# A change to a kernel

A Trainium2 kernel in raw Bass. Each change is traced through the code before it is run; then its result is given, and at the end why.

## The inputs

From the reference program:

~~~python
D_MODEL = 1024
BATCH = 1
SEQ = 512
DEPTH = 1
GRID_W = 64
CTX_LEN = 256
RMS_EPS = 1e-6
D_MIX = 2 * D_MODEL
HEAD_DIM = 64
SSD_WIDTH = D_MIX // 2
SSD_HEADS = SSD_WIDTH // HEAD_DIM
SSD_GROUPS = 4
SSD_HPG = SSD_HEADS // SSD_GROUPS
SSD_STATE = 128
SSD_CONV = 5
SSD_CHUNK = 128
SSD_CONV_DIM = SSD_WIDTH + 2 * SSD_GROUPS * SSD_STATE
HY_WIDTH = D_MIX - SSD_WIDTH
HY_HEADS = HY_WIDTH // HEAD_DIM
HY_ORDER = 2
HY_SHORT = 3
HY_EMB = 33
HY_BANDS = (HY_EMB - 1) // 2
HY_HIDDEN = 64
HY_TARGET = 1e-2
HY_FAST_DECAY = 0.3
HY_SLOW_DECAY = 1.5
HY_MAX_DECAY = math.log(HY_TARGET) / HY_FAST_DECAY
HY_MIN_DECAY = math.log(HY_TARGET) / HY_SLOW_DECAY
PEER_HEADS = 8
PEER_KEYS = 128
PEER_EXPERTS = PEER_KEYS * PEER_KEYS
PEER_TOPK = 16
PEER_DKEY = 256
PEER_BLOCK = 128
OFF_XBC = SSD_WIDTH
OFF_DT = OFF_XBC + SSD_CONV_DIM
OFF_HY = OFF_DT + 2 * SSD_HEADS
D_IN_PROJ = OFF_HY + (HY_ORDER + 1) * HY_WIDTH
DEPTH_2 = 2
ROPE_THETA = 10000.0
Q_BLOCK = 128
MLA_HEADS = 8
def setup_inputs(seed=0):
    out = dict(first_inputs(seed))
    for name, value in second_inputs(seed + 1).items():
        if name != "x":
            out[name + "_2"] = value
    return out
def setup_inputs(seed=0):
    import zlib
    import numpy as np
    out = dict(_drawn_inputs(seed))
    spreads = {}
    factors = {'ctx': 3.095,
     'norm1': 2.821,
     'ssd_conv_b': 3.69,
     'ssd_d': 8.0,
     'ssd_norm': 4.584,
     'hy_b1': 3.011,
     'hy_norm': 4.807,
     'final_norm': 2.749,
     'ctx_2': 3.59,
     'b_mod_2': 8.0,
     'ln1_g_2': 11.782,
     'ln1_b_2': 12.63,
     'ln2_g_2': 11.363,
     'ln2_b_2': 13.233,
     'ffn_conv_b_2': 38.386,
     'mla_q_norm_2': 8.0,
     'mla_w_qb_2': 7.876,
     'mla_kv_norm_2': 8.0,
     'mla_w_kvb_2': 2.805,
     'swa_sink_2': 64.0,
     'diff_lam_q1_2': 2.905,
     'diff_lam_k1_2': 5.572,
     'diff_lam_q2_2': 8.0,
     'diff_lam_k2_2': 8.0,
     'diff_subln_g_2': 64.0}
    for name, (base, spread) in spreads.items():
        noise = np.random.default_rng([zlib.crc32(name.encode()), seed]).standard_normal(out[name].shape)
        drawn = base * np.exp(spread * noise) if base else spread * noise
        out[name] = jnp.asarray(drawn.astype(out[name].dtype))
    for name, factor in factors.items():
        out[name] = (out[name] * factor).astype(out[name].dtype)
    return out
~~~

## The kernel

This version passes the check below. Parts that the changes do not touch are left out, as marked.

~~~python
import math
from contextlib import ExitStack
import numpy as np
import concourse.bass as bass
from concourse import mybir
F = mybir.dt.float32
FR = mybir.dt.float32r
U32 = mybir.dt.uint32
ALU = mybir.AluOpType
AF = mybir.ActivationFunctionType
AX = mybir.AxisListType.X
EPS = 1e-6
# ... lines 13 to 17 left out
SQ = ["ident", "ones", "le", "ge", "gt", "lt", "m256", "m1024", "m64", "m128", "iota", "r96", "r128",
      "bandlo", "bandhi"]
VECS = [("norm1", 8), ("convw", 80), ("convb", 16), ("ssd_norm", 8), ("hyw", 72), ("hyb", 24), ("hbias", 16),
        ("hy_norm", 8), ("norm2", 8), ("final_norm", 8), ("bmod", 48), ("dtb", 1), ("hyb1", 1), ("hyb2", 1),
        ("fr0", 1), ("fr1", 1), ("ln1g", 16), ("ln1b", 16), ("ln2g", 16), ("ln2b", 16), ("fcw", 132),
        ("fcb", 44), ("bmod2", 96), ("qn", 2), ("kvn", 1), ("subln", 1), ("c1", 16),
# ... lines 24 to 26 left out
def v3(ap, b):
    return ap.rearrange("p (a b) -> p a b", b=b)
def v4(ap, b, c):
    return ap.rearrange("p (a b c) -> p a b c", b=b, c=c)
def bc(ap, axis, shape):
    return ap.unsqueeze(axis).to_broadcast(shape)
# ... lines 33 to 35 left out
    def up(self, *name):
        self.n += 1
        if name:
            self.name(*name)
        return self.sem, 1
    def name(self, *name):
        assert name not in self.names, name
        self.names[name] = self.n
    def at(self, *name):
        return self.sem, 1 if self.table is None else self.table[name]
    def now(self):
        return self.sem, self.n
# ... lines 48 to 50 left out
    def up(self):
        self.n += 16
        return self.sem, 16
    def at(self, nth=1):
# ... lines 55 to 69 left out
class Blank:
    def then_inc(self, sem, n):
        return self
    def op(self, *a, **k):
        return self
    wait_ge = matmul = transpose = activation = copy = mul = square = op
# ... lines 76 to 79 left out
        self.nc, self.size, self.offset, self.at, self.names = nc, size, offset, 0, {}
    def take(self, name, n, dtype=F):
        self.at += -self.at % 8
        a, self.at = self.at, self.at + n
        assert self.at <= self.size, (name, self.at, self.size)
        key = f"{name}_{a}_{n}"
        if key not in self.names:
            self.names[key] = self.nc.alloc_sbuf_tensor_at(key, [128, n], dtype, offset=self.offset + 4 * a)
        return self.names[key][:, :]
# ... lines 89 to 92 left out
        self.ap, self.table, self.use, self.user, self.prev, self.ends, self.at = ap, table, {}, [None] * 8, {}, {}, {}
    def take(self, name, n=1, among=(0, 1, 2, 3, 4, 5, 6, 7)):
        i = self.at.get(among, 0)
        i += -i % n
        if i + n > len(among):
            i = 0
        self.at[among] = (i + n) % len(among)
        ids = among[i:i + n]
        assert ids[-1] - ids[0] == n - 1 and name not in self.use, name
        self.use[name] = ids
        self.prev[name] = [self.user[b] for b in ids]
        for b in ids:
            self.user[b] = name
        return self.of(name)
    def of(self, name):
        ids = self.use[name]
        return self.ap[:, 512 * ids[0]:512 * (ids[-1] + 1)]
# ... lines 110 to 113 left out
    def over(self, name, *counts):
        self.ends.setdefault(name, []).extend(counts)
# ... lines 116 to 120 left out
    def of(self, name, cols=None):
        i = self.place[name]
        s, w, parts = i % self.n, self.order[i][2], self.order[i][3]
        return self.ap[0:parts, 1024 * s:1024 * s + w]
# ... lines 125 to 127 left out
    def over(self, name, *counts):
        assert name not in self.ends
        self.ends[name] = counts
# ... lines 131 to 137 left out
class Weights:
# ... lines 139 to 159 left out
    def hi(self, ac, name):
        k = self.k
        for t in self.when[name]:
            ac.wait_ge(k.R.at(t), self.prev[t] and k.P.at("used", self.prev[t]))
            ac.e.copy(self.pair(t)[0], k.R.of(t)).then_inc(*k.A.up("hi", t))
# ... lines 165 to 177 left out
def mm(e, out, w, x, first=True, last=True):
    return e.matmul(out, w, x, start=first, stop=last, skip_group_check=True)
# ... lines 180 to 183 left out
        bank = k.B.take((name, s))
# ... lines 185 to 191 left out
def project_abreast(k, pe, names, x, segs, each, among=(0, 1, 2, 3, 4, 5, 6, 7)):
# ... lines 193 to 197 left out
    for q in range(8):
        qs = slice(128 * q, 128 * q + 128)
# ... lines 200 to 215 left out
def tensor_columns(k, pe, key, sources, n, w, among=(0, 1, 2, 3, 4, 5, 6, 7)):
    bank = k.B.take((key, "col"), 1, among)
    pe.wait_ge(k.B.free((key, "col")))
    for i2, (x, ready) in enumerate(sources):
        for c in range(n):
            pe.wait_ge(ready(c))
            i = mm(pe.e, bank[:, c:c + 1], x[:, 128 * c:128 * c + 128], w, i2 == 0 and c == 0, i2 == len(sources) - 1)
    i.then_inc(*k.P.up(key, "col"))
def tensor_along(k, pe, key, segs, among=(0, 1, 2, 3, 4, 5, 6, 7)):
# ... lines 225 to 227 left out
    for s, (a, b) in enumerate(segs):
        bank = k.B.of((key, "rb", s))
        pe.wait_ge(k.V.at(key, "r"))
        for c in range(a // 128, b // 128):
            i = mm(pe.e, bank[:, 128 * c - a:128 * c - a + 128], k.r8[:, c:c + 1].to_broadcast([128, 128]), k.sq["ident"])
# ... lines 233 to 244 left out
def turn_in(k, e, out, src):
    n = src.shape[0]
    return e.transpose(out, src, k.sq["ident"][0:n, 0:n])
def everyone(k, eng, stage):
    eng.wait_ge(k.P.at("end", stage), k.V.at("end", stage), k.A.at("end", stage), k.G.at("end", stage))
def lay_inproj(k):
    m = k.mem
    m.at = k.base
# ... lines 253 to 265 left out
    m.at = sprev
# ... lines 267 to 270 left out
    m.at = k.rest
    k.f3 = v3(m.take("xin", 4096), 512)
    m.at = k.base
    k.c3 = v3(m.take("cin", 2048), 256)
    m.at = at_xl
    k.sqt, k.rstd1 = [m.take("sq1", 768) for _ in range(2)], m.take("rstd1", 768)
    m.at = at_BT
    k.mrow = m.take("mrow", 2048)
    k.wdt = [m.rounded("wdt", 256) for _ in range(2)]
    m.at = at_small
    k.crow0 = m.take("crow0", 1024)
    k.z3, k.xl3, k.xc3, k.B3, k.C3, k.Bt3 = v3(zT, 512), v3(xl, 1024), v3(xc, 1024), v3(BT, 512), v3(CT, 512), v3(Btok, 512)
    k.Sp = Sprev.rearrange("p (d c n) -> p d c n", d=2, c=4)
    k.xlflat, k.BTflat = xl, BT
    sm = k.small
    k.dtT = Btok[0:32, 0:768]
    k.dtp = [Btok[:, 768 + 192 * i:960 + 192 * i] for i in range(8)]
    k.dt1, k.a1 = sm[:, 1024:1216], sm[:, 1216:1408]
    k.dt, k.a = v3(k.dt1, 32), v3(k.a1, 32)
    k.inputs1 = ((0, 512, k.f3, k.gain_l, k.fh, k.fl), (512, 768, k.c3, k.gain_c, k.ch, k.cl))
# ... lines 291 to 297 stand in the diff
            mm(e, bank[:, 0:n], k.sq["m1024"], k.sqt[j % 2][:, 0:n], j == 0, j == 7).then_inc(*P.up("sq1", s, j))
    banks = [B.take(("mod0", q)) for q in range(4)]
    cond = k.vec["c1"]
    pe.wait_ge(A.at("cond1"))
    for j in range(8):
        for hf in range(2):
# ... lines 304 to 316 stand in the diff
    pe.wait_ge(V.at("f1", 1, 7))
    def turned(j):
        lat = k.sil[j % 3] if j < 8 else k.B3[:, j - 8, :]
        bank = B.take(("xT", j), 2)
        pe.wait_ge(A.at("silu1", j), B.free(("xT", j)))
        for q in range(6):
            src = lat[:, 128 * q:128 * q + 128] if q < 4 else k.sil[j % 3][:, 128 * q:128 * q + 128]
            i = turn_in(k, e, bank[:, 128 * q:128 * q + 128], src)
# ... lines 325 to 327 left out
        bank = B.take(("wdt", s))
# ... lines 329 to 332 left out
    for j in range(16):
        project(k, pe, ("win", 8 + j), k.fx, SEG2 if j < 12 else SEG1)
        if j == 0:
            bank = B.take("dtT")
            pe.wait_ge(V.at("dtin", 1), B.free("dtT"))
            for q in range(6):
                i = turn_in(k, e, bank[:, 32 * q:32 * q + 32], k.dtT[:, 128 * q:128 * q + 128])
            i.then_inc(*P.up("dtT"))
        if j == 6:
            b0, b1 = B.take("ssdE0"), B.take("ssdE1")
            pe.wait_ge(V.at("dt"), B.free("ssdE0"), B.free("ssdE1"))
            for n, mk in enumerate(["le", "ge", "gt", "lt", "ones", "ones"]):
                o = b0[:, 96 * n:96 * n + 96] if n < 5 else b1[:, 0:96]
                i = mm(e, o, k.sq[mk], k.a[:, :, 16 * (n % 2):16 * (n % 2) + 16])
            i.then_inc(*P.up("ssdE"))
        if 1 < j < 14:
            turned(j - 2)
    P.name("end", "inproj")
def vector_inproj(k, dv):
    e, P, V, A, B, R = dv.e, k.P, k.V, k.A, k.B, k.R
    dv.wait_ge(k.consts)
    for s, (lo, hi, src, g, xh, xo) in enumerate(k.inputs1):
        o = k.rstd1[:, lo:hi]
        dv.wait_ge(P.at("sq1", s, 7))
        e.tensor_scalar(o, B.of(("ms1", s))[:, 0:hi - lo], EPS, None, ALU.add).then_inc(*V.up("ms1", s))
        B.over(("ms1", s), V.now())
        dv.wait_ge(A.at("sqrt1", s))
        e.reciprocal(o, o).then_inc(*V.up())
        dv.wait_ge(V.now())
        for j in range(8):
            e.tensor_tensor(src[:, j, :], src[:, j, :], o, ALU.mult).then_inc(*V.up("norm1", s, j))
    m = k.mod1
    dv.wait_ge(P.at("modT"))
    e.tensor_tensor(m[:, 0:16, :], v3(B.of("modT")[:, 0:32], 2), bc(k.vec["bmod"][:, 0:16], 2, [128, 16, 2]),
                    ALU.add).then_inc(*V.up("mod0"))
    B.over("modT", V.now())
    dv.wait_ge(V.now())
    e.scalar_tensor_tensor(out=k.gain_l, in0=m[:, 8:16, 0], scalar=1.0, in1=k.vec["norm1"], op0=ALU.add, op1=ALU.mult).then_inc(*V.up())
    e.scalar_tensor_tensor(out=k.gain_c, in0=m[:, 8:16, 1], scalar=1.0, in1=k.vec["norm1"], op0=ALU.add, op1=ALU.mult).then_inc(*V.up("gain1"))
    for s, (lo, hi, src, g, xh, xo) in enumerate(k.inputs1):
        for j in range(8):
            dv.wait_ge(A.at("f1", s, j))
            e.tensor_tensor(xo[j], src[:, j, :], xh[j].bitcast(F), ALU.subtract).then_inc(*V.up("f1", s, j))
    def step(j):
        w = R.of(("wmod", j))
        dv.wait_ge(R.at(("wmod", j)), A.at("crow0"))
# ... lines 379 to 383 left out
    def turned(j):
        bank = B.of(("xT", j))
        dv.wait_ge(P.at("xT", j))
        if j < 8:
            c0 = slice(128 * j, 128 * j + 128)
            e.tensor_copy(k.xl3[:, :, c0], v3(bank[:, 0:512], 128)).then_inc(*V.up())
            e.tensor_copy(k.xc3[:, :, c0], v3(bank[:, 512:768], 128)).then_inc(*V.up("xT", j))
        else:
            c0 = slice(128 * (j - 8), 128 * (j - 8) + 128)
            e.tensor_copy(k.Bt3[:, :, c0], v3(bank[:, 0:768], 128)).then_inc(*V.up("xT", j))
        B.over(("xT", j), V.now())
    def dt_in():
        for s, (a, b) in enumerate(SEG2):
            dv.wait_ge(P.at("wdt", s))
            e.tensor_scalar(k.dtT[:, a:b], B.of(("wdt", s))[0:32, 0:b - a], k.vec["dtb"][0:32, :], None, ALU.add).then_inc(*V.up("dtin", s))
# ... lines 399 to 406 left out
    def dt_two():
# ... lines 408 to 431 left out
        e.tensor_tensor(v3(a, 32), v3(dt, 32), bc(AA, 1, [128, 6, 32]), ALU.mult).then_inc(*V.up("dt"))
    dt_in()
    for j in range(16):
        raw, acc = k.raws[j % 2], k.accs[j % 2]
        w = k.vec["convw"][:, 5 * j:5 * j + 5]
        dv.wait_ge(A.at("raw1", j), j > 1 and A.at("silu1", j - 2) or None)
        for lo, n, base in ((0, 512, 0), (512, 256, 516))[:2 if j < 12 else 1]:
            a = acc[:, lo:lo + n]
            e.tensor_scalar(a, raw[:, base:base + n], w[:, 0:1], k.vec["convb"][:, j:j + 1], ALU.mult, ALU.add).then_inc(*V.up())
# ... lines 441 to 445 left out
        if 1 < j < 14:
            turned(j - 2)
# ... lines 448 to 451 left out
        if j == 9:
            dv.wait_ge(A.at("ssdE"), V.now())
            for d in range(2):
                e.tensor_tensor(k.wd4[:, d], k.dt[:, :, 16 * d:16 * d + 16], k.E5[:, 1, d], ALU.mult).then_inc(*V.up("wd", d))
    dv.wait_ge(V.now())
    for a in (16, 40):
        e.tensor_tensor(m[:, a:a + 8, 0], m[:, a:a + 8, 0], k.vec["bmod"][:, a:a + 8], ALU.add).then_inc(*V.up())
    V.name("end", "inproj")
# ... lines 460 to 465 stand in the diff
        ac.wait_ge(k.xin[s].at())
        for j in range(8):
            ac.wait_ge(P.at("sq1", s, j - 2) if j > 1 else P.at("sq1", 0, 6 + j) if s else None)
            e.square(k.sqt[j % 2][:, 0:n], src[:, j, :]).then_inc(*A.up("sq1", s, j))
# ... lines 470 to 482 stand in the diff
            ac.wait_ge(V.at("norm1", s, j), V.at("gain1"))
            x = src[:, j, :]
            e.activation(x, x, AF.Identity, scale=g[:, j:j + 1], bias=k.mod1[:, j, s:s + 1]).then_inc(*A.up())
            ac.wait_ge(A.now())
            e.copy(xh[j], x).then_inc(*A.up("f1", s, j))
    for j in range(8):
        if j:
            W.hi(ac, ("win", j))
        ac.wait_ge(P.at(("win", j), 0), V.at("f1", 1, 7))
        e.activation(k.z3[:, j, :], B.of((("win", j), 0)), AF.Silu).then_inc(*A.up("z", j))
        B.over((("win", j), 0), A.now())
    for j in range(16):
        raw, acc, si = k.raws[j % 2], k.accs[j % 2], k.sil[j % 3]
        if j == 0:
            ac.wait_ge(k.R.at("wdt"))
            e.copy(k.wdt[0], k.R.of("wdt")).then_inc(*A.up("hi", "wdt"))
# ... lines 499 to 510 left out
        for s, (off, n) in enumerate(((2, 512), (518, 256))[:2 if j < 12 else 1]):
            ac.wait_ge(P.at(("win", 8 + j), s), V.at("conv1", j - 2) if j > 1 else k.G.at("raw1", j))
            e.copy(raw[:, off:off + n], B.of((("win", 8 + j), s))[:, 0:n]).then_inc(*A.up())
# ... lines 514 to 516 left out
        if j >= 12:
            e.activation(k.C3[:, j - 12, :], acc[:, 0:512], AF.Silu).then_inc(*A.up("silu1", j))
            continue
        ac.wait_ge(j > 2 and P.at("xT", j - 3) or None)
        if j < 8:
            e.activation(si, acc, AF.Silu).then_inc(*A.up("silu1", j))
        else:
            e.activation(k.B3[:, j - 8, :], acc[:, 0:512], AF.Silu).then_inc(*A.up())
            e.activation(si[:, 512:768], acc[:, 512:768], AF.Silu).then_inc(*A.up("silu1", j))
# ... lines 526 to 543 left out
    m.at = k.rest
# ... lines 545 to 549 left out
    m.at = k.rest + 6656
# ... lines 551 to 553 left out
    m.at = k.rest + 7424
# ... lines 555 to 558 left out
    for at in (5120, 7424):
        m.at = k.rest + at
        k.xws.append(m.take("xw", 1024))
SIX = (0, 1, 2, 3, 4, 5)
ORDERS = ((0, (4, 5, 0, 1, 2)), (1, (5, 4, 3, 2, 1)))
MASKS = [("le", "gt", "le"), ("ge", "lt", "ge")]
def tensor_ssd(k, pe):
    e, P, V, A, G, B, S = pe.e, k.P, k.V, k.A, k.G, k.B, k.sq
    pe.wait_ge(V.at("xT", 11))
    for d, order in ORDERS:
        for st, c in enumerate(order):
# ... lines 570 to 572 left out
            for g in range(4):
                i = mm(e, bank[:, 256 * g:256 * g + 256], k.Bt3[:, c, 128 * g:128 * g + 128], xw[:, 256 * g:256 * g + 256])
            i.then_inc(*P.up("st", d, st))
    P.name("end", "ssd1")
    def both(c):
        cs = slice(128 * c, 128 * c + 128)
        bank = B.take(("CB", c), 1, SIX)
        pe.wait_ge(A.at("end", "inproj"), B.free(("CB", c)))
        for g in range(4):
            i = mm(e, bank[:, 128 * g:128 * g + 128], k.B3[:, g, cs], k.C3[:, g, cs])
        i.then_inc(*P.up("CB", c))
    def carried(c, d):
        cs = slice(128 * c, 128 * c + 128)
        bank = B.take(("off", c, d), 2, SIX)
        pe.wait_ge(V.at("end", "ssd1"), B.free(("off", c, d)))
        for g in range(4):
            i = mm(e, bank[:, 256 * g:256 * g + 256], k.C3[:, g, cs], k.Sp[:, d, c, 256 * g:256 * g + 256])
        i.then_inc(*P.up("off", c, d))
    def inside(n):
# ... lines 592 to 594 left out
        for h in range(4):
            o = slice(256 * g + 64 * h, 256 * g + 64 * h + 64)
            for d in range(2):
                i = mm(e, yb[:, o], k.M[2 * (g % 2) + d][:, 128 * h:128 * h + 128], k.xdg[n % 6][:, 256 * d + 64 * h:256 * d + 64 * h + 64], d == 0, d == 1)
        i.then_inc(*P.up("yb", c, g))
    def turned(c):
        pe.wait_ge(V.at("y", c))
        for i2 in range(2):
            bank = B.take(("yT", c, i2), 1, SIX)
            pe.wait_ge(B.free(("yT", c, i2)))
            for q in range(4):
                f = 4 * i2 + q
                i = turn_in(k, e, bank[:, 128 * q:128 * q + 128], k.ys[c % 2][:, 128 * f:128 * f + 128])
            i.then_inc(*P.up("yT", c, i2))
    both(0)
    for n in range(16):
        c, g = divmod(n, 4)
        for d in range(2):
            bank = B.take(("L", c, g, d), 1, SIX)
            pe.wait_ge(G.at("aL", c, g, d), B.free(("L", c, g, d)))
            for h in range(4):
                i = mm(e, bank[:, 128 * h:128 * h + 128], k.aL[d][:, 128 * h:128 * h + 128], S[MASKS[d][2]])
# ... lines 617 to 622 left out
        if g == 1 and c:
            turned(c - 1)
# ... lines 625 to 630 left out
    turned(3)
    P.name("end", "ssd2")
def vector_ssd(k, dv):
    e, P, V, A, G, B, S = dv.e, k.P, k.V, k.A, k.G, k.B, k.sq
    E5, Sp = k.E5, k.Sp
    everyone(k, dv, "inproj")
    for d, order in ORDERS:
        prev, cur = None, (0 if d == 0 else 3)
        for st, c in enumerate(order):
# ... lines 640 to 648 left out
            else:
                dv.wait_ge(V.now())
                e.tensor_tensor(v3(dst, 64), v3(Sp[:, d, prev, :], 64), bc(E5[:, 2, d, c], 2, [128, 16, 64]), ALU.mult).then_inc(*V.up())
# ... lines 652 to 657 left out
    def masks(c):
        bank = B.of(("CB", c))
        dv.wait_ge(P.at("CB", c), V.now())
        for d in range(2):
            e.tensor_tensor(v3(k.CB[d], 128), v3(bank, 128), bc(S[MASKS[d][0]], 1, [128, 4, 128]), ALU.mult).then_inc(*V.up())
        B.over(("CB", c), V.now())
        dv.wait_ge(V.now())
    def inside(c, g):
        for d in range(2):
            M = k.M[2 * (g % 2) + d]
            dv.wait_ge(A.at("M", c, g, d))
            e.tensor_tensor(v3(M, 128), v3(M, 128), bc(k.CB[d][:, 128 * g:128 * g + 128], 1, [128, 4, 128]), ALU.mult).then_inc(*V.up("M", c, g, d))
    def carried(c, d):
        dv.wait_ge(P.at("off", c, d), P.at("yT", c - 2, 1) if c > 1 else None, V.now())
        e.tensor_tensor(v3(tmp if d else k.ys[c % 2], 64), v3(B.of(("off", c, d)), 64), bc(E5[:, 0, d, c], 2, [128, 16, 64]), ALU.mult).then_inc(*V.up())
# ... lines 673 to 677 left out
    def skipped(c):
        dv.wait_ge(V.now())
        e.tensor_tensor(v3(tmp, 64), v3(k.xl3[:, c, :], 64), bc(k.row["dskip"], 2, [128, 16, 64]), ALU.mult).then_inc(*V.up())
# ... lines 681 to 721 left out
    e, P, V, A, B = ac.e, k.P, k.V, k.A, k.B
# ... lines 723 to 732 left out
def pool_ssd(k, po):
    e, P, V, A, G, S = po.e, k.P, k.V, k.A, k.G, k.sq
    n = 0
    for d, order in ORDERS:
        po.wait_ge(V.at("wd", d), V.at("xT", 7))
        for st, c in enumerate(order):
# ... lines 739 to 741 left out
            e.tensor_tensor(v3(xw, 64), v3(xs, 64), bc(k.wd4[:, d, c], 2, [128, 16, 64]), ALU.mult).then_inc(*G.up("xw", d, st))
# ... lines 743 to 745 left out
    for n in range(16):
        c, g = divmod(n, 4)
        po.wait_ge(P.at("yb", *divmod(n - 6, 4)) if n > 5 else None)
        for d in range(2):
            h0 = 16 * d + 4 * g
            e.tensor_tensor(v3(k.xdg[n % 6][:, 256 * d:256 * d + 256], 64), v3(k.xl3[:, c, 256 * g:256 * g + 256], 64),
                            bc(k.dt[:, c, h0:h0 + 4], 2, [128, 4, 64]), ALU.mult).then_inc(*G.up("xd", n, d))
# ... lines 753 to 758 left out
def tensor_means(k, pe, key, n, sq, place, rows, among=(0, 1, 2, 3, 4, 5, 6, 7)):
    bank = k.B.take((key, "ms"), 1, among)
    pe.wait_ge(k.B.free((key, "ms")))
    for i in range(n):
        pe.wait_ge(k.A.at(key, "sq", i))
        mm(pe.e, bank[0:rows, :], place(i), sq(i), i == 0, i == n - 1).then_inc(*k.P.up(key, "sq", i))
# ... lines 765 to 774 left out
def tensor_back(k, pe, key, g, w, out, among=(0, 1, 2, 3, 4, 5, 6, 7)):
    bank = k.B.take((key, "back", g), 1, among)
    pe.wait_ge(k.V.at(key, "inverse"), k.B.free((key, "back", g)))
    mm(pe.e, bank, w, out).then_inc(*k.P.up(key, "back", g))
def lay_hyena(k):
    m = k.mem
    m.at = k.base + 12288
    k.v, k.x1, k.x2 = (v3(m.take(n, 4096), 512) for n in ("hv", "hx1", "hx2"))
    k.dft1, k.dft2, k.dft3 = m.take("dft1", 2304), m.take("dft2", 2048), m.take("dft3", 2048)
    at = m.at
    m.at = k.base + 24576
    k.zsq, k.zr = [m.take("zsq", 512) for _ in range(8)], m.take("zr", 512)
    m.at = at
# ... lines 788 to 794 left out
    m.at = top
# ... lines 796 to 800 left out
    m.at = k.base + 4096
    k.ut, k.fE, k.fO = (v3(m.take(n, 2048), 512) for n in ("ut", "fE", "fO"))
    k.Wk = [m.take("Wk", 512) for _ in range(4)]
ORDER_HY = [(hf, od) for hf in range(2) for od in range(2)]
# ... lines 805 to 808 left out
def tensor_hyena(k, pe):
    e, P, V, A, G, B, R = pe.e, k.P, k.V, k.A, k.G, k.B, k.R
    for j in range(24):
# ... lines 812 to 817 left out
        if j == 8:
# ... lines 819 to 821 left out
            mm(e, bank[0:64, :], w1[0:33, :], zp).then_inc(*P.up("sin0"))
            R.over("zpos", P.now())
            R.over("hyw1", P.now())
        if j == 15:
            bank = B.take("sin1")
            pe.wait_ge(R.at("hyw2"), A.at("sin", 0), B.free("sin1"))
            mm(e, bank, R.of("hyw2"), k.h2[0:64, :]).then_inc(*P.up("sin1"))
            R.over("hyw2", P.now())
    P.name("end", "hyin")
    def filters(n):
        hf, od = ORDER_HY[n]
        w3 = R.of(("hyw3", n))
        bank = B.take(("dir", n))
# ... lines 835 to 838 left out
        for q in range(4):
            for c, hx in enumerate((k.h2, k.h2n)):
                bank = B.take(("fil", n, q, c))
                pe.wait_ge(B.free(("fil", n, q, c)))
                mm(e, bank, hx[:, 128 * q:128 * q + 128], w3).then_inc(*P.up("fil", n, q, c))
# ... lines 844 to 847 left out
    for n, (hf, od) in enumerate(ORDER_HY):
# ... lines 849 to 881 left out
        for j in range(4):
            bank = B.take(("inv", n, j), 1, EIGHT if n < 3 else (2, 3, 4, 5, 6, 7))
            pe.wait_ge(B.free(("inv", n, j)), G.at("eo", n, 3), V.at("eo0", n))
            js = slice(128 * j, 128 * j + 128)
# ... lines 886 to 891 left out
def vector_hyena(k, dv):
    e, P, V, A, G, B, R = dv.e, k.P, k.V, k.A, k.G, k.B, k.R
    everyone(k, dv, "ssd2")
    dst = [k.v, k.x1, k.x2]
    def angles(s):
# ... lines 897 to 899 left out
        e.tensor_scalar(h, B.of("sin%d" % s)[0:p, :], k.vec["hyb%d" % (s + 1)][0:p, :], k.vec["fr%d" % s][0:p, :], ALU.add, ALU.mult).then_inc(*V.up())
# ... lines 901 to 910 left out
    for j in range(24):
# ... lines 912 to 914 left out
        e.tensor_scalar(acc, raw[:, 1:513], w[:, 0:1], k.vec["hyb"][:, j:j + 1], ALU.mult, ALU.add).then_inc(*V.up())
# ... lines 916 to 937 left out
    def filters(n):
        hf, od = ORDER_HY[n]
# ... lines 940 to 957 left out
    def fold(n):
        hf, od = ORDER_HY[n]
# ... lines 960 to 966 left out
    for n, (hf, od) in enumerate(ORDER_HY):
# ... lines 968 to 990 left out
        for j in range(4):
# ... lines 992 to 994 left out
            turned = vm.rearrange("p (c r) -> p r c", r=8)
# ... lines 996 to 1004 left out
            if od == 0:
                e.tensor_tensor(turned, v3(y, 64), v3(k.x1[:, m, :], 64), ALU.mult).then_inc(*V.up())
            else:
                e.tensor_tensor(v3(k.x2[:, m, :], 64), v3(k.x2[:, m, :], 64), turned, ALU.mult).then_inc(*V.up("x2", m))
# ... lines 1009 to 1012 left out
def scalar_hyena(k, ac):
    e, P, V, A, G, B, W = ac.e, k.P, k.V, k.A, k.G, k.B, k.W
    everyone(k, ac, "ssd2")
    for j in range(24):
        W.hi(ac, ("win", 24 + j))
        ac.wait_ge(P.at(("win", 24 + j), 0), V.at("hconv", j - 2) if j > 1 else G.at("hraw"))
        e.copy(k.hraw[j % 2][:, 2:514], B.of((("win", 24 + j), 0))).then_inc(*A.up("hraw", j))
# ... lines 1020 to 1028 left out
        if j == 18:
# ... lines 1030 to 1032 left out
            e.copy(k.h2n[0:64, :], k.h2[0:64, :]).then_inc(*A.up())
# ... lines 1034 to 1036 left out
    for n, (hf, od) in enumerate(ORDER_HY):
# ... lines 1038 to 1043 left out
        for q in range(4):
            ac.wait_ge(P.at("uT", n, q), P.at("U", n - 1, 3, 1) if n else None)
            e.copy(k.ut[:, q, :], B.of(("uT", n, q))).then_inc(*A.up("ut", n, q))
# ... lines 1047 to 1052 left out
    e, P, V, A, G, B, W = po.e, k.P, k.V, k.A, k.G, k.B, k.W
# ... lines 1054 to 1086 left out
    k.mem.at = k.base + 8192
# ... lines 1088 to 1090 left out
    e, P, V, B, R = pe.e, k.P, k.V, k.B, k.R
# ... lines 1092 to 1120 left out
def vector_out(k, dv):
    e, P, V, A, B, R = dv.e, k.P, k.V, k.A, k.B, k.R
# ... lines 1123 to 1129 left out
    e.tensor_copy(v3(k.KK[0:16, 512:1536], 64), bc(k.sq["ident"][0:16, 0:16], 2, [16, 16, 64])).then_inc(*V.up())
# ... lines 1131 to 1141 left out
    for j in range(8):
        for i in STEPS_OUT[j]:
            step(i)
        if j == 7:
            dv.wait_ge(V.now())
            e.tensor_tensor(m[:, 24:40, 0], m[:, 24:40, 0], k.vec["bmod"][:, 24:40], ALU.add).then_inc(*V.up())
            dv.wait_ge(V.now())
            e.scalar_tensor_tensor(out=k.pg2, in0=m[:, 32:40, 0], scalar=1.0, in1=k.vec["norm2"], op0=ALU.add, op1=ALU.mult).then_inc(*V.up())
# ... lines 1150 to 1154 left out
def scalar_out(k, ac):
    A, V, x2 = k.A, k.V, k.x2
    ac.wait_ge(k.crow[0].at(2))
    ac.e.activation(k.crow0b, k.crow0b, AF.Silu).then_inc(*A.up("crow0b"))
# ... lines 1159 to 1178 left out
def squares(k, key, total, sq):
    return [(total, lambda c: k.G.at(key, 5)), (sq[2], lambda c: k.A.at(key, 6)), (sq[3], lambda c: k.A.at(key, 7))]
# ... lines 1181 to 1185 left out
    m.at = k.base
    k.pfh, k.pfl = [m.rounded("pfh", 512) for _ in range(8)], [m.rounded("pfl", 512) for _ in range(8)]
    m.at = low = k.base + 12288
    k.psq, k.psum = [m.take("psq", 512) for _ in range(4)], m.take("psum2", 512)
    k.pg2 = m.take("pg2", 8)
    k.pft = [m.take("pft", 512) for _ in range(8)]
    m.at = low
# ... lines 1193 to 1205 left out
    m.at = at1 + 5120
    k.EG.append(m.take("EG", 512))
    m.at = at1
    k.o1 = [m.take("o1", 512) for _ in range(NO)]
    k.o2 = [m.take("o2", 512) for _ in range(NO)]
    m.at = at2
    k.gl0 = [m.take("gl0", 512) for _ in range(6)]
    k.stage = [m.take("stage", 4096) for _ in range(2)]
    m.at = k.base + 8192
    k.gl0 += [m.take("gl0", 512) for _ in range(8)]
    m.at = 53184 - 6 * 1024 - 2048 * 7
    k.hlate = v3(m.take("hlate", 4096), 512)
    m.at = low
# ... lines 1219 to 1223 left out
    m.at = low
    m.at = low + 4096
    k.fsq, k.fsum = [m.take("fsq", 512) for _ in range(4)], m.take("fsum", 512)
def tensor_route(k, pe):
    e, P, V, A, G, B = pe.e, k.P, k.V, k.A, k.G, k.B
# ... lines 1229 to 1232 left out
        bank = B.take(("sc", n))
# ... lines 1234 to 1249 left out
        bank = B.take(("eg", tt), 1, (6, 7))
# ... lines 1251 to 1257 left out
        bank = B.take(("sp", u), 1, SIX)
# ... lines 1259 to 1286 left out
    at = 128 + 4 * u % 128
    return k.sq["iota"].unsqueeze(1).to_broadcast([128, 4, 128]), bc(k.B.of(("eg", u // 32))[:, at:at + 4], 2, [128, 4, 128])
def top16(k, dv, groups):
    e, V = dv.e, k.V
# ... lines 1291 to 1303 left out
def vector_route(k, dv):
    e, P, V, A, G, B, S = dv.e, k.P, k.V, k.A, k.G, k.B, k.sq
# ... lines 1306 to 1329 left out
    def choose(tt):
# ... lines 1331 to 1333 left out
        for lo, hi, w, at in ((0, 4, 16, 0), (4, 16, 4, 64)):
            for hd in range(8):
                o = c3[:, hd, at:at + w * (hi - lo)].rearrange("p (i j) -> p i j", j=w)
                shape = [128, hi - lo, w]
                e.tensor_tensor(o, bc(v4_[:, hd, 0, lo:hi], 2, shape), bc(v4_[:, hd, 1, 0:w], 1, shape), ALU.add).then_inc(*V.up())
# ... lines 1339 to 1365 left out
        place, row, tmp = k.cand[:, 0:128], k.cand[:, 128:256], k.cand[:, 256:384]
# ... lines 1367 to 1383 left out
        for s, which in ((0, row), (1, place)):
# ... lines 1385 to 1389 left out
            e.tensor_tensor(o4, o4, bc(f4[:, :, s, :], 2, [128, 8, 16, 16]), ALU.mult).then_inc(*V.up())
# ... lines 1391 to 1400 left out
        e.tensor_tensor(g3, g3, bc(k.mx, 2, [128, 8, 16]), ALU.mult).then_inc(*V.up("gate", tt))
    def chosen(tt):
        dv.wait_ge(P.at("eg", tt))
        bank = B.of(("eg", tt))
# ... lines 1405 to 1430 left out
def scalar_route(k, ac):
    e, P, V, A, B, W = ac.e, k.P, k.V, k.A, k.B, k.W
# ... lines 1433 to 1443 left out
    def scores(n):
        ac.wait_ge(P.at("sc", n), V.at("top", n - 3) if n > 2 else None)
        e.copy(k.sc[n % 3], B.of(("sc", n))).then_inc(*A.up("sc", n))
        B.over(("sc", n), A.now())
    for n in range(16):
# ... lines 1449 to 1451 left out
        e.copy(k.qs[n % 2], B.of((("wq", n), 0))).then_inc(*A.up("qs", n))
# ... lines 1453 to 1480 left out
    def spread(u):
# ... lines 1482 to 1484 left out
        e.copy(sg[:, :, 4 * q:4 * q + 4], B.of(("sp", u)).rearrange("p (t e) -> p e t", e=128)).then_inc(*A.up("sp", u))
# ... lines 1486 to 1501 left out
    e, P, V, G, W, S = po.e, k.P, k.V, k.G, k.W, k.sq
# ... lines 1503 to 1531 left out
def tensor_experts(k, pe):
    e, P, V, A, G, B, W = pe.e, k.P, k.V, k.A, k.G, k.B, k.W
    everyone(k, pe, "route")
    def down(gi):
# ... lines 1536 to 1538 left out
        for j in range(8):
            bank = B.take(("down", gi, j))
            pe.wait_ge(B.free(("down", gi, j)))
            js = slice(128 * j, 128 * j + 128)
# ... lines 1543 to 1558 left out
    e, P, V, A, B, R = dv.e, k.P, k.V, k.A, k.B, k.R
# ... lines 1560 to 1562 left out
    def up(n):
        b = n // 4
        G4 = k.Gb[b % 2].rearrange("p (c e t) -> p c e t", c=16, e=4)
        x, y = gelus(k, n), k.pr[n % 3]
        dv.wait_ge(A.at("gelu", n), k.Gl[b % 2].at(b // 2 + 1))
        e.tensor_tensor(v3(y, 32), v3(x, 32), G4[:, :, n % 4, :], ALU.mult).then_inc(*V.up("act", n))
        dv.wait_ge(A.at("Ah", n), P.at("used", ("V", n - 4)) if n > 3 else None)
        e.tensor_tensor(k.Al[n % 4], y, k.Ah[n % 4].bitcast(F), ALU.subtract).then_inc(*V.up("A", n))
# ... lines 1571 to 1581 left out
        both = 48 if i == 0 else 16
# ... lines 1583 to 1609 left out
def scalar_experts(k, ac):
    e, P, V, A, B, W = ac.e, k.P, k.V, k.A, k.B, k.W
    everyone(k, ac, "route")
    def up(n):
        W.hi(ac, ("U", n))
        ac.wait_ge(P.at(("U", n), 0), V.at("A", n - 3) if n - 3 >= EARLY else None)
        e.activation(gelus(k, n), B.of((("U", n), 0)), AF.Gelu).then_inc(*A.up("gelu", n))
        B.over((("U", n), 0), A.now())
    def rounded(n):
        ac.wait_ge(V.at("act", n), P.at("used", ("V", n - 4)) if n > 3 else None)
        e.copy(k.Ah[n % 4], k.pr[n % 3]).then_inc(*A.up("Ah", n))
# ... lines 1621 to 1625 left out
    for gi in range(NG):
# ... lines 1627 to 1632 left out
        for i in range(2 if gi == 4 else 0):
            ac.wait_ge(k.crow[1 + i].at())
            e.activation(k.cb2[i], k.cb2[i], AF.Silu).then_inc(*A.up("crow2", i))
# ... lines 1636 to 1666 left out
    m.at = k.base
# ... lines 1668 to 1686 left out
    e, V, c = dv.e, k.V, k.lnv[key]
# ... lines 1688 to 1698 left out
    e, V, c = dv.e, k.V, k.lnv[key]
# ... lines 1700 to 1719 left out
def scalar_apply(k, ac, key, src, segs, tmp, fh):
    e, A, c = ac.e, k.A, k.lnv[key]
# ... lines 1722 to 1732 left out
    for s, (a, b) in enumerate(segs):
        e.copy(k.rstd[:, a:b], k.B.of((src, "rb", s))[:, 0:b - a]).then_inc(*A.up(key, "rstd", s))
        k.B.over((src, "rb", s), A.now())
def vector_keep(k, dv, key, n):
    e, V, c = dv.e, k.V, k.lnv[key]
# ... lines 1738 to 1748 left out
    e, V = dv.e, k.V
# ... lines 1750 to 1754 left out
def scalar_last(k, ac):
    for j in range(8):
        x = k.X[:, j, 0:512]
        ac.wait_ge(k.V.at("last", j))
        ac.e.activation(x, x, AF.Identity, bias=k.vec["ln2b"][:, 8 + j:9 + j]).then_inc(*k.A.up("out", j, "last"))
# ... lines 1760 to 1766 left out
        bank = k.B.of((key, "mean", s))
# ... lines 1768 to 1783 left out
    tensor_columns(k, pe, key, [(total, lambda c: k.A.at(key, "sums", c // 4))], n, k.sel, SIX)
    tensor_along(k, pe, key, segs, (6, 7))
def vector_norm(k, dv, key, segs):
    e, V, B = dv.e, k.V, k.B
# ... lines 1788 to 1795 left out
def scalar_norm(k, ac, key, segs, sqt, total):
    e, A, n = ac.e, k.A, segs[-1][1]
# ... lines 1798 to 1800 left out
    for s, (a, b) in enumerate(segs):
        ac.wait_ge(k.P.at(key, "var", 7))
        e.copy(total[:, a:b], k.B.of((key, "var", s))[:, 0:b - a]).then_inc(*A.up(key, "sums", s))
# ... lines 1804 to 1822 left out
        bank = k.B.take((name, s), 1, among)
# ... lines 1824 to 1831 left out
    e, V, B = dv.e, k.V, k.B
# ... lines 1833 to 1853 left out
        m.at = k.top
# ... lines 1855 to 1860 left out
def tensor_feed(k, pe, i, segs, before, after):
    e, P, V, A, G, B, W, f = pe.e, k.P, k.V, k.A, k.G, k.B, k.W, k.ff[i]
# ... lines 1863 to 1865 left out
    def up(gi):
        for j in (2 * gi, 2 * gi + 1):
            if j == 0:
                project_abreast(k, pe, [("gate", i, j), ("up", i, j)], fx, segs, lambda q: second_made(k, key, q), SIX)
                continue
            project_in(k, pe, ("gate", i, j), fx, segs, None, EIGHT)
            project_in(k, pe, ("up", i, j), fx, segs, None, EIGHT)
    def down(gi):
        js = (2 * gi, 2 * gi + 1)
# ... lines 1875 to 1879 left out
        pe.wait_ge([W.split(("down", i, j)) for j in js], V.at(key, "hl", js[1]))
# ... lines 1881 to 1902 left out
def vector_feed(k, dv, i, segs, m, before, after):
    e, P, V, A, G, B, f = dv.e, k.P, k.V, k.A, k.G, k.B, k.ff[i]
# ... lines 1905 to 1909 left out
    def up(gi):
        for j in (2 * gi, 2 * gi + 1):
            raw, acc, x = f.raws[j % 2], f.accs[j % 2], f.hid[j % 2]
            w = k.vec["fcw"][:, 66 * i + 3 * j:66 * i + 3 * j + 3]
            dv.wait_ge(A.at(key, "raw", j))
            for base, (a, b) in zip((1, 517), segs):
                o, w0 = acc[:, a:b], b - a
                e.tensor_scalar(o, raw[:, base:base + w0], w[:, 0:1], k.vec["fcb"][:, 22 * i + j:22 * i + j + 1], ALU.mult, ALU.add).then_inc(*V.up())
                for q in (1, 2):
                    dv.wait_ge(V.now())
                    e.scalar_tensor_tensor(out=o, in0=raw[:, base + q:base + q + w0], scalar=w[:, q:q + 1], in1=o, op0=ALU.mult, op1=ALU.add).then_inc(*V.up())
            V.name(key, "conv", j)
            dv.wait_ge(A.at(key, "silu", j))
            for s, (a, b) in enumerate(segs):
                dv.wait_ge(P.at(("up", i, j), s))
                e.tensor_tensor(x[:, a:b], acc[:, a:b], B.of((("up", i, j), s))[:, 0:b - a], ALU.mult).then_inc(*V.up())
                B.over((("up", i, j), s), V.now())
            V.name(key, "hid", j)
            dv.wait_ge(A.at(key, "hh", j), P.at("used", ("down", i, j - 4)) if j > 3 else None)
            e.tensor_tensor(f.hl[j % 4], x, f.hh[j % 4].bitcast(F), ALU.subtract).then_inc(*V.up(key, "hl", j))
# ... lines 1930 to 1946 left out
def scalar_feed(k, ac, i, segs, m, before, after):
    e, P, V, A, G, B, W, f = ac.e, k.P, k.V, k.A, k.G, k.B, k.W, k.ff[i]
# ... lines 1949 to 1952 left out
    def up(gi):
        for j in (2 * gi, 2 * gi + 1):
            raw, acc, x = f.raws[j % 2], f.accs[j % 2], f.hid[j % 2]
            if j:
                W.hi(ac, ("gate", i, j))
            for s, (off, (a, b)) in enumerate(zip((2, 518), segs)):
                ac.wait_ge(P.at(("gate", i, j), s), V.at(key, "conv", j - 2) if j > 1 else G.at(key, "raw"))
                e.copy(raw[:, off:off + b - a], B.of((("gate", i, j), s))[:, 0:b - a]).then_inc(*A.up())
                B.over((("gate", i, j), s), A.now())
            A.name(key, "raw", j)
            ac.wait_ge(V.at(key, "conv", j))
            e.activation(acc, acc, AF.Silu).then_inc(*A.up(key, "silu", j))
            W.hi(ac, ("up", i, j))
            ac.wait_ge(V.at(key, "hid", j), P.at("used", ("down", i, j - 4)) if j > 3 else None)
            e.copy(f.hh[j % 4], x).then_inc(*A.up(key, "hh", j))
# ... lines 1968 to 1986 left out
    def up(gi):
        for j in (2 * gi, 2 * gi + 1):
            if j:
                W.lo(po, ("gate", i, j))
            W.lo(po, ("up", i, j))
# ... lines 1992 to 2018 left out
def tensor_scores(k, pe, at, i, ready):
    e, P, B, u, key = pe.e, k.P, k.B, at.units[i], at.key
    pe.wait_ge(ready)
    many = 1 if u.n <= 512 else 2
    banks = [B.take((key, "s", i, w), many, SIX) for w in range(2)]
# ... lines 2024 to 2047 left out
    s, before = at.s(i, w), 2 * i + w - len(at.st)
# ... lines 2049 to 2055 left out
def tensor_attend(k, pe, at, ready, prepare):
    e, P, V, A, B, key = pe.e, k.P, k.V, k.A, k.B, at.key
    N = len(at.units)
    def turned(i, w):
        u, p = at.units[i], at.p(i, w)
        bank = B.take((key, "pt", i, w), 1 if u.keys <= 512 else 2, SIX)
# ... lines 2062 to 2085 left out
    e, P, V, A, B, key = dv.e, k.P, k.V, k.A, k.B, at.key
# ... lines 2087 to 2108 left out
def scalar_attend(k, ac, at, prepare):
    e, P, V, A, B, key = ac.e, k.P, k.V, k.A, k.B, at.key
# ... lines 2111 to 2113 left out
    def turned(i, w):
        n, before = at.units[i].keys, at.last_values(i, w)
        ac.wait_ge(P.at(key, "pt", i, w), P.at(key, "o", before) if before is not None else None)
        e.copy(at.pt(i, w)[:, 0:n], B.of((key, "pt", i, w))[:, 0:n]).then_inc(*A.up(key, "pt", i, w))
        B.over((key, "pt", i, w), A.now())
    def values(i):
        ac.wait_ge(P.at(key, "o", i))
        e.copy(at.units[i].out[0], B.of((key, "o", i))[:, 0:128]).then_inc(*A.up(key, "o", i))
# ... lines 2122 to 2140 left out
def tensor_differ(k, pe, at):
    e, P, V, A, G, B, key = pe.e, k.P, k.V, k.A, k.G, k.B, at.key
# ... lines 2143 to 2145 left out
    def turned(i, w):
# ... lines 2147 to 2169 left out
def vector_differ(k, dv, at):
    e, P, V, A, B, key = dv.e, k.P, k.V, k.A, k.B, at.key
# ... lines 2172 to 2178 left out
    def turned(i):
# ... lines 2180 to 2196 left out
def scalar_differ(k, ac, at):
    e, P, V, A, G, B, key = ac.e, k.P, k.V, k.A, k.G, k.B, at.key
# ... lines 2199 to 2204 left out
    def turned(i):
        ac.wait_ge(P.at(key, "pt", i, 0), P.at(key, "o", i - 2) if i > 1 else None)
        e.copy(at.PT[i % 2][:, 0:512], B.of((key, "tail"))[:, 0:512]).then_inc(*A.up(key, "pt", i))
    def values(i):
        ac.wait_ge(P.at(key, "o", i))
        e.copy(at.units[i].out, B.of((key, "tail"))[:, 512:640]).then_inc(*A.up(key, "o", i))
# ... lines 2211 to 2230 left out
def tensor_rotate(k, pe, name, x, rot, count, p=128, among=EIGHT):
    bank = k.B.take(("rot", name), 1, among)
    pe.wait_ge(count, k.B.free(("rot", name)))
    mm(pe.e, bank[0:p, :], k.sq[rot][0:p, 0:p], x).then_inc(*k.P.up("rot", name))
def vector_rotate(k, dv, name, sin, tmp, before, p=128):
# ... lines 2236 to 2248 left out
    m.at = at_in = k.top + -k.top % 8
# ... lines 2250 to 2260 left out
    m.at = at_in + 4 * 768
    f.kb += [m.take("kb", 768) for _ in range(2)]
    f.Pm = f.P + [m.take("Pm", 768) for _ in range(2)]
    m.at = at_in + 13 * 768
# ... lines 2265 to 2294 left out
    f.at = Attention("eva", units, lambda i, w: (f.Pm if i < 24 else f.Pw)[(2 * i + w) % 6], f.PT, k.st)
# ... lines 2296 to 2322 left out
def evacuate(k, ac, name, out, p=128, segs=SEG2, split=True, times=None):
    if split:
        k.W.hi(ac, name)
    for s, (a, b) in enumerate(segs):
# ... lines 2327 to 2329 left out
        else:
            ac.e.copy(out[0:p, a:b], k.B.of((name, s))[0:p, 0:b - a]).then_inc(*k.A.up("ev", name, s))
# ... lines 2332 to 2336 left out
def tensor_even(k, pe):
    e, P, V, A, G, B, W, f = pe.e, k.P, k.V, k.A, k.G, k.B, k.W, k.ev
# ... lines 2339 to 2347 left out
    for c in range(6):
        bank = B.take(("Vm", c))
        pe.wait_ge(B.free(("Vm", c)))
        mm(e, bank, f.kva[:, 128 * c:128 * c + 128], f.wkv[:, 512:1024]).then_inc(*P.up("Vm", c))
# ... lines 2352 to 2359 left out
        bank = B.take(("Vs", c))
# ... lines 2361 to 2368 left out
    def prepare(h):
# ... lines 2370 to 2379 left out
        for s, (a, b) in enumerate(SEG2):
            bank = B.take(("kb", h, s), 1, SIX)
            pe.wait_ge(B.free(("kb", h, s)))
            mm(e, bank[0:64, 0:b - a], f.wkv[:, 64 * h:64 * h + 64], f.kva[:, a:b]).then_inc(*P.up("kb", h, s))
# ... lines 2384 to 2391 left out
def vector_even(k, dv):
    e, P, V, A, G, B, f, m = dv.e, k.P, k.V, k.A, k.G, k.B, k.ev, k.mods2[0]
# ... lines 2394 to 2415 left out
    for j in range(2):
        e.scalar_tensor_tensor(out=f.qa[:, j, :], in0=f.qa[:, j, :], scalar=k.vec["qn"][:, j:j + 1], in1=rstd, op0=ALU.mult, op1=ALU.mult).then_inc(*V.up())
    V.name("qa")
    vector_rms(k, dv, "kvn", 1, rstd)
    e.scalar_tensor_tensor(out=f.kva, in0=f.kva, scalar=k.vec["kvn"], in1=rstd, op0=ALU.mult, op1=ALU.mult).then_inc(*V.up("kva"))
    vector_rotate(k, dv, "kr", f.s96, f.tmp, k.ropel.at(), 96)
    before = G.at("rot", "kr")
    for j in range(4):
        vector_rotate(k, dv, ("qs", j), f.s128, f.tmp, before)
        before = G.at("rot", ("qs", j))
# ... lines 2426 to 2437 left out
    e.tensor_tensor(k.sel, k.sq["ident"][:, 0:1], k.sq["ident"][:, 64:65], ALU.add).then_inc(*V.up())
# ... lines 2439 to 2441 left out
def scalar_even(k, ac):
    e, P, V, A, G, B, W, f, m = ac.e, k.P, k.V, k.A, k.G, k.B, k.W, k.ev, k.mods2[0]
# ... lines 2444 to 2458 left out
    for c in range(6):
        ac.wait_ge(P.at("Vm", c), second_made(k, "ev", 7), second_made(k, "ev", 6), [G.at("ev", "f", j) for j in SECONDS])
        e.copy(f.Vm[:, c, :], B.of(("Vm", c))).then_inc(*A.up("Vm", c))
# ... lines 2462 to 2466 left out
    for c in range(6):
        ac.wait_ge(P.at("Vs", c))
        e.copy(f.Vs[:, c, :], B.of(("Vs", c))[:, 0:128]).then_inc(*A.up("Vs", c))
# ... lines 2470 to 2472 left out
    def prepare(h):
# ... lines 2474 to 2479 left out
        for s, (a, b) in enumerate(SEG2):
            ac.wait_ge(P.at("kb", h, s))
            e.copy(kk[0:64, a:b], B.of(("kb", h, s))[0:64, 0:b - a]).then_inc(*A.up("kb", h, s))
# ... lines 2483 to 2521 left out
    m.at = k.top + -k.top % 8
# ... lines 2523 to 2556 left out
def tensor_odd(k, pe):
# ... lines 2558 to 2570 left out
    for hf in range(2):
        for c in range(6):
            B.take(("Vd", hf, c))
            pe.wait_ge(B.free(("Vd", hf, c)))
# ... lines 2575 to 2600 left out
def vector_odd(k, dv):
# ... lines 2602 to 2615 left out
    e.tensor_scalar(k.sub, k.vec["subln"], 1.0 - LAMBDA_INIT, None, ALU.mult).then_inc(*V.up())
# ... lines 2617 to 2641 left out
def scalar_odd(k, ac):
# ... lines 2643 to 2651 left out
    for hf in range(2):
        for kq in range(4):
            W.hi(ac, ("dv", 4 * hf + kq))
        for c in range(6):
            ac.wait_ge(P.at(("dv", 4 * hf + 3), c), second_made(k, "od", 7), second_made(k, "od", 6), [G.at("od", "f", j) for j in SECONDS])
            e.copy(f.Vd[:, c, 512 * hf:512 * hf + 512], B.of(("Vd", hf, c))).then_inc(*A.up("Vd", hf, c))
# ... lines 2658 to 2666 left out
    for h in range(8):
        ac.wait_ge(V.at("odn", "o", h))
        e.copy(f.oh[h], f.O[:, h, :]).then_inc(*A.up("odn", "oh", h))
# ... lines 2670 to 2857 left out
    def up(gi):
        t = []
        for j in (2 * gi, 2 * gi + 1):
            t += [(("gate", i, j), d["wgate"][22 * i + j], 1024, 4, 6, 0), (("up", i, j), d["wup"][22 * i + j], 1024, 4, 6, 0)]
        return t
# ... lines 2863 to 3088 left out
~~~

## The check

Each version is built for the chip and then run in the instruction-level simulator with its race detector on. The run must end, and the outputs must be finite and agree with the reference within bounds. A version can fail by a data race, a semaphore race, a deadlock, NaN or inf, wrong values, a read of memory that it has not written, or a refusal by the build. The simulator fills memory that was never written with NaN and refuses most reads of bytes that still belong to an earlier tile. The race detector takes semaphore waits and drains, with what follows from them, as order. Queue order serves between TensorE's matmuls and transposes, except in the row-tile case below; on another engine it does not order a compute instruction's write after an earlier compute instruction's read, whatever the distance. It also counts as data races, when nothing orders them, two engines on one PSUM bank and 32-partition quadrant, reads included; two matmuls from different row tiles of one tiling mode into one bank and quadrant; and two Pool instructions in which different Q7 cores both read or both write the same 16 partitions, the cores being counted from each operand's start partition. A wait on an engine's compute instruction covers its earlier compute instructions. Most reads of SBUF or PSUM bytes last written under another tensor's name are refused, padding included.

## Change 1, to the kernel above

~~~diff
--- before.py
+++ after.py
@@ -291,7 +291,7 @@
 def tensor_inproj(k, pe):
     e, P, V, A, B, R = pe.e, k.P, k.V, k.A, k.B, k.R
     pe.wait_ge(k.consts)
-    for s, n in enumerate((512, 256)):
+    def squares(s, n):
         bank = B.take(("ms1", s))
         for j in range(8):
             pe.wait_ge(A.at("sq1", s, j))
@@ -304,13 +304,18 @@
             w = R.of(("wmod0", j, hf))
             pe.wait_ge(R.at(("wmod0", j, hf)))
             for q in range(2):
-                i = mm(e, banks[2 * hf + q][0:2, :], cond[:, 2 * j:2 * j + 2], w[:, 512 * q:512 * q + 512], j == 0, j == 7)
+                i = mm(e, banks[2 * hf + q][64 * q:64 * q + 2, :], cond[:, 2 * j:2 * j + 2], w[:, 512 * q:512 * q + 512], j == 0, j == 7)
             i.then_inc(*P.up("mod0", j, hf))
             R.over(("wmod0", j, hf), P.now())
+        if j == 3:
+            squares(0, 512)
+        if j == 6:
+            squares(1, 256)
     bank = B.take("modT")
     for j in range(16):
         pe.wait_ge(A.at("mrow", j // 4))
-        i = turn_in(k, e, bank[:, 2 * j:2 * j + 2], k.mrow[0:2, 128 * j:128 * j + 128])
+        r = slice(64 * (j // 4 % 2), 64 * (j // 4 % 2) + 2)
+        i = e.transpose(bank[:, 2 * j:2 * j + 2], k.mrow[r, 128 * j:128 * j + 128], k.sq["ident"][r, r])
     i.then_inc(*P.up("modT"))
     for j in range(8):
         project(k, pe, ("win", j), k.fx, SEG1, each=None if j else lambda q: V.at("f1", 0, q))
@@ -460,6 +465,8 @@
 def scalar_inproj(k, ac):
     e, P, V, A, B, R, W = ac.e, k.P, k.V, k.A, k.B, k.R, k.W
     ac.wait_ge(k.consts)
+    cond = k.vec["c1"]
+    e.activation(cond, cond, AF.Silu).then_inc(*A.up("cond1"))
     W.hi(ac, ("win", 0))
     for s, (lo, hi, src, g, xh, xo) in enumerate(k.inputs1):
         n = hi - lo
@@ -470,13 +477,12 @@
         o = k.rstd1[:, lo:hi]
         ac.wait_ge(V.at("ms1", s))
         e.activation(o, o, AF.Sqrt).then_inc(*A.up("sqrt1", s))
-    cond = k.vec["c1"]
-    e.activation(cond, cond, AF.Silu).then_inc(*A.up("cond1"))
     ac.wait_ge(k.crow[0].at())
     e.activation(k.crow0, k.crow0, AF.Silu).then_inc(*A.up("crow0"))
     for q in range(4):
         ac.wait_ge(P.at("mod0", 7, 1))
-        e.copy(k.mrow[0:2, 512 * q:512 * q + 512], B.of(("mod0", q))[0:2, :]).then_inc(*A.up("mrow", q))
+        r = slice(64 * (q % 2), 64 * (q % 2) + 2)
+        e.copy(k.mrow[r, 512 * q:512 * q + 512], B.of(("mod0", q))[r, :]).then_inc(*A.up("mrow", q))
         B.over(("mod0", q), A.now())
     for s, (lo, hi, src, g, xh, xo) in enumerate(k.inputs1):
         for j in range(8):
~~~

### Trace

1. The diff, hunk by hunk.
 - Hunk 1, TensorE: the `for s, n` loop becomes `def squares(s, n)`, which takes bank `("ms1", s)` when called.
 - Hunk 2, TensorE: the mod0 outputs move from `[0:2, :]` to `[64 * q:64 * q + 2, :]`. `squares(0, 512)` runs after j = 3 and `squares(1, 256)` after j = 6. The modT transposes read `k.mrow[r, ...]` and `ident[r, r]` with r starting at 0 or 64.
 - Hunk 3, ScalarE: the `cond1` Silu moves ahead of `W.hi(ac, ("win", 0))`.
 - Hunk 4, ScalarE: the old `cond1` lines go. The mrow copies use partitions r = 0..1 for even q and 64..65 for odd q.

2. Bank numbering. `take` hands out banks in rotation. Before, ms1 took 0 and 1, mod0 took 2 to 5 and modT took 6. Now `banks = [B.take(("mod0", q)) for q in range(4)]` comes first and gives 0 to 3. `squares(0, ...)` takes 4, `squares(1, ...)` takes 5 and modT takes 6. All seven are distinct first uses in this stage, so the missing `B.free` waits raise no reuse. Later takers wait on `B.free`, and `over` is still called for ms1 (VectorE), mod0 (ScalarE) and modT (VectorE). Does `squares` clobber the caller's j? It has its own local j and bank, and `e`, `B`, `A`, `P`, `k` come from the enclosing function. The numbering is sound.

3. Accumulation groups. For mod0, bank 2·hf+q gets start at j = 0 and stop at j = 7. With q = 0 the output is partitions 0..1, with q = 1 partitions 64..65, each in its own bank, so no group's `first_mm` clears another's bits. The ms1 groups that now run between j = 3 and j = 4 and between j = 6 and j = 7 write banks 4 and 5, so they leave the open mod0 groups alone.

4. Is an output at partition 64 legal for the mod0 matmul? The Trainium skill's page "TensorE: Matmul & The Clock Gate" takes the column tile from the output's start partition, and allows 0/32/64/96. Both operands still span 128 partitions, so the row position is unchanged at 0. The two q values differ in column tile only and go to different banks. No conflict arises there.

5. Can the new order deadlock?
 - ScalarE: cond1, `W.hi(("win", 0))`, squares of s = 0, sqrt of s = 0, squares of s = 1, sqrt, crow0, mrow.
 - TensorE: mod0 for j = 0..3 needs cond1, which now comes before everything else but `k.consts`, and the wmod0 tiles. Then `squares(0)` waits for `A.at("sq1", 0, j)`. ScalarE's square j waits for `P.at("sq1", s, j - 2)`, two behind, so the pair advances: squares 0 and 1 free, square 2 after matmul 0, square 7 after matmul 5.
 - VectorE waits for `P.at("sq1", 0, 7)`, writes ms1, and ScalarE takes its sqrt. TensorE meanwhile does mod0 for j = 4..6 and then `squares(1)`, whose ScalarE squares wait for `P.at("sq1", 0, 6)` and `(0, 7)`, both already issued.
 - mod0 j = 7 follows, then mrow.
 Could the load ring stall on ("win", 0)? In the passing code TensorE began mod0 only after every square, which came after `W.hi(("win", 0))`; so that tile had to arrive with no wmod0 tile released, and it still can. No cycle appears in the printed lines.

6. Who writes cond before the matmuls read it? The Silu now runs right after `ac.wait_ge(k.consts)`, and TensorE keeps `pe.wait_ge(A.at("cond1"))`. ScalarE's neighbour `W.hi` touches other memory. The crow0 lines keep their own wait. Closed by the cond1 wait.

7. The mrow copies. `ac.wait_ge(P.at("mod0", 7, 1))` covers every earlier TensorE instruction. For q = 1 the copy reads bank 1 at partitions 64..65, written by hf = 0, q = 1 of the loop; for q = 3 bank 3 likewise, written by hf = 1, q = 1. Bank index 2·hf+q makes the parity of the bank equal to the matmul's q, so `64 * (q % 2)` matches. Input and output share partitions 64..65. The bytes are all written.

8. The modT transposes, by hand. For j = 0..3, j // 4 = 0, so r = 0..1; j = 4..7 gives r = 64..65; j = 8..11 gives r = 0..1; j = 12..15 gives r = 64..65. Columns 128·j lie within the block that copy q = j // 4 wrote, so the values match the wait `A.at("mrow", j // 4)`. `ident[64:66, 64:66]` is a 2×2 identity starting at the data's partition. The operands agree and sit at a legal start.

9. What does r = 64 do to the array position? The same TensorE page takes the row tile from where the operands start in SBUF. So j = 0..3 run on the row tile at 0, and j = 4..7 on the row tile at 64. Each has two contraction rows and 128 output columns, so both belong to one tiling mode. All sixteen write `bank[:, 2 * j:2 * j + 2]`: one bank, bank 6, all 128 partitions, hence all four quadrants.

10. Does anything order j = 3 before j = 4? The only wait between them is `pe.wait_ge(A.at("mrow", 1))`. The mrow 1 copy on ScalarE waits for `("mod0", 7, 1)` alone, which precedes every transpose, so it says nothing about transpose 3 being complete. The sole increment is on the last transpose, `i.then_inc(*P.up("modT"))`, and TensorE does not wait on it within the loop. Queue order is what remains, and the check states that it does not serve across row tiles.
 Disjoint columns do not help: the skill's page "PSUM — Partial Sum Buffer" says different row tiles may not access the same bank at the same time, that software must synchronise them, and it measures `PSUM_COLLISION` for two TensorE writes from different row tiles into one bank and quadrant. The pairs 3/4, 7/8 and 11/12 are all bare. Before the change `k.mrow[0:2, ...]` kept every transpose on row tile 0, where queue order was enough. This is a data race on PSUM bank 6.

11. Remaining places. `project(k, pe, ("win", 0), ...)` follows with a bank of its own. VectorE's read of modT waits `P.at("modT")`, the last transpose's count. Nothing further turns up there.

12. Weighing. The moved squares, the moved Silu and the column-tile outputs all close. The fault is the transposes from row tiles 0 and 64 into the one modT bank with no completion wait between them. It does not depend on schedule, since no ordering edge exists on any run. The forecast is a data race report, met at transpose j = 4 against those of j = 0..3.

Verdict before the run: it fails with a data race (chance of passing: 7 in 100).

### Result

The version failed with a data race.

~~~text
PsumBankConflict: PSUM bank conflict (core 0): PE WRITE(psum) and the earlier PE WRITE(psum) both use PSUM bank 6, partitions 0-31, and nothing orders them: the earlier instruction is PE instruction #52 and engine PE is only synchronized with PE instructions through #48. PSUM collision: two Tensor Engine matmuls from different row tiles (stationary operands at SBUF partitions 0 and 64, tiling mode 32x128) write the same PSUM bank quadrant (partitions 0-127 and 0-127) without ordering. The PE array runs different row tiles of one tiling mode concurrently; on trn2 this is NRT error 1004 (PSUM_COLLISION) at 4 or more fp32 columns per matmul and silently wrong sums at 1-2 columns.
Prior Instruction I-552 :  PE Matmult out=[dt.float32@psum_set+3078:[[4096, 128], [1, 2]]] in=[dt.float32@squares_0_1920_49_set:[[1920, 2], [1, 2]], dt.float32@mrow_19664_2048_120_set+384:[[2048, 2], [1, 128]]] start_tensor_calc=True stop_tensor_calc=True is_transpose=True tile_size=(32, 128) tile_position=(0, 0) 
Current Instruction I-554 :  PE Matmult wait:S[scalar_done]>=25 out=[dt.float32@psum_set+3080:[[4096, 128], [1, 2]]] in=[dt.float32@squares_0_1920_49_set+122944:[[1920, 2], [1, 2]], dt.float32@mrow_19664_2048_120_set+131584:[[2048, 2], [1, 128]]] start_tensor_calc=True stop_tensor_calc=True is_transpose=True tile_size=(32, 128) tile_position=(64, 0) 
~~~

## Trying a fix

Step 10 found this fault. The message's I-552 is transpose j = 3, PE #52, at offset 3078 and tile position (0, 0); I-554 is j = 4 at 3080 and (64, 0), in bank 6. PE is synchronised only through #48. Completion waits at j = 4, 8 and 12 are needed.

~~~diff
--- before.py
+++ after.py
@@ -315,7 +315,11 @@
     for j in range(16):
         pe.wait_ge(A.at("mrow", j // 4))
+        if j in (4, 8, 12):
+            pe.wait_ge(P.at("modT", j // 4 - 1))
         r = slice(64 * (j // 4 % 2), 64 * (j // 4 % 2) + 2)
         i = e.transpose(bank[:, 2 * j:2 * j + 2], k.mrow[r, 128 * j:128 * j + 128], k.sq["ident"][r, r])
-    i.then_inc(*P.up("modT"))
+        if j % 4 == 3:
+            i.then_inc(*P.up("modT", j // 4))
+    P.name("modT")
     for j in range(8):
         project(k, pe, ("win", j), k.fx, SEG1, each=None if j else lambda q: V.at("f1", 0, q))
~~~

Transposes 3, 7, 11 and 15 now carry increments, and each change of row tile waits for the preceding one to complete. These waits look only backwards, so they close no cycle. P.name keeps "modT" at the last count for VectorE. Bank numbering stays as it was. The remaining risk is three extra TensorE counts in an unprinted helper, or a fault after transpose 4 that the first report hid; both seem small. Chance of passing: 90 in 100.

The patched version passed the check.

The run confirms that completion waits at j = 4, 8 and 12 satisfy the check; the patched version was not run on a chip. The patch cures the fault: each wait orders the earlier row tile's writes to the shared bank. It adds no wait beyond the row-tile changes, but gives up overlap between row tiles there. A separate bank for each row tile, with VectorE's `modT` read adapted, is another place to mend.

## Why change 1 failed

The check's rule decides the case: TensorE queue order does not serve across row tiles, so two writes from different row tiles of one tiling mode into one bank and quadrant must be ordered by a completion wait or a drain, directly or through another engine. Before the change `k.mrow[0:2, ...]` kept all the transposes on one row tile, where queue order was enough.

A chip is at risk too: the PSUM skill page measures error 1004 for different row tiles in one bank and quadrant at four or more columns, and silently wrong sums at one or two. These transposes write two columns; this kernel on a chip is not run.

The trace in hindsight. The forecast was right. Step 10 decided it, naming the pair 3/4 that the message prints. Its PSUM page citation is right, though at two columns the page's measured outcome is silently wrong sums rather than the error. Step 5 leaned on the left-out load order and `W.hi`; the patched version keeps that order, so its deadlock doubt is settled for the check. The column-tile outputs of step 4 also stand in the patched version.

To carry over. When a TensorE operand moves to another start partition, find its row tile and check that no matmul or transpose from a different row tile of the same tiling mode writes the same PSUM bank and quadrant unless a completion wait or a drain, directly or through another engine, orders the two; disjoint columns and queue order are not enough.
